# A change to a kernel

A Trainium2 kernel in Tile. Each change is traced through the code before it is run; then its result is given, and at the end why.

## The inputs

From the reference program:

~~~python
D_MODEL = 2048
BATCH = 1
SEQ = 256
DEPTH = 1
HEAD_DIM = 128
N_MEM = 256
GRID_W = 64
DIL_PAIRS = ((128, 1), (512, 4), (2048, 16))
A_HEADS_PER_GROUP = 2
A_HEADS = A_HEADS_PER_GROUP * len(DIL_PAIRS)
A_BLOCK = 64
B_Q_HEADS = 6
B_KV_HEADS = 2
B_QBLOCK = 128
ROPE_THETA = 10000.0
C_HEADS = 4
N_BRANCH = 3
REL_BUCKETS = 32
REL_MAX_DIST = 1024
D_FF = -(-8 * D_MODEL // (3 * 256)) * 256
EPS = 1e-6
NEG = -1e30
A_W = A_HEADS * HEAD_DIM
A_OUT_W = A_HEADS_PER_GROUP * HEAD_DIM
B_QW = B_Q_HEADS * HEAD_DIM
B_KVW = B_KV_HEADS * HEAD_DIM
C_W = C_HEADS * HEAD_DIM
IN_SPLITS = (A_W, A_W, A_W, B_QW, B_KVW, B_KVW, C_W, N_BRANCH * D_MODEL)
IN_W = sum(IN_SPLITS)
NSA_HEADS = 16
NSA_KV_GROUPS = 4
HEADS_PER_GROUP = NSA_HEADS // NSA_KV_GROUPS
NSA_WIDTH = NSA_HEADS * HEAD_DIM
KV_WIDTH = NSA_KV_GROUPS * HEAD_DIM
CMP_LEN = 32
CMP_STRIDE = 16
SLC_LEN = 64
SLC_TOP_N = 16
SLC_LOCAL = 2
FORCE_BONUS = 1e4
WINDOW = 512
WIN_Q_BLOCK = 128
SLC_Q_BLOCK = 32
LRU_WIDTH = 2048
def setup_inputs(seed=0):
    out = dict(first_inputs(seed))
    for name, value in second_inputs(seed + 1).items():
        if name != "x":
            out[name + "_2"] = value
    return out
def setup_inputs(seed=0):
    import zlib
    import numpy as np
    out = dict(_drawn_inputs(seed))
    spreads = {}
    factors = {'g_mix': 6.054,
     'g_qa': 8.0,
     'g_ka': 8.0,
     'g_qb': 8.0,
     'g_kb': 8.0,
     'g_mem': 8.0,
     'g_qc': 8.0,
     'g_kc': 8.0,
     'ada_b_2': 3.202,
     'norm1_g_2': 8.0,
     'cmp_pos_k_2': 8.0,
     'cmp_w1_k_2': 5.49,
     'cmp_w2_k_2': 5.489,
     'cmp_pos_v_2': 45.026,
     'lru_conv_b_2': 8.0,
     'lru_wa_2': 3.602,
     'lru_ba_2': 52.824,
     'lru_bi_2': 25.143,
     'norm2_g_2': 8.0,
     'ffn_conv_b_2': 27.75,
     'final_g_2': 7.397,
     'g_ffn': 2.787}
    for name, (base, spread) in spreads.items():
        noise = np.random.default_rng([zlib.crc32(name.encode()), seed]).standard_normal(out[name].shape)
        drawn = base * np.exp(spread * noise) if base else spread * noise
        out[name] = jnp.asarray(drawn.astype(out[name].dtype))
    for name, factor in factors.items():
        out[name] = (out[name] * factor).astype(out[name].dtype)
    return out
~~~

## The kernel

This version passes the check below. Parts that the changes do not touch are left out, as marked.

~~~python
import math
from collections import deque
from contextlib import ExitStack
import numpy as np
import concourse.bass as bass
import concourse.tile as tile
from concourse import mybir
from concourse._compat import with_exitstack
F32 = mybir.dt.float32
F32R = mybir.dt.float32r
AF = mybir.ActivationFunctionType
OP = mybir.AluOpType
AX = mybir.AxisListType
# ... lines 14 to 18 left out
HD = 128
# ... lines 20 to 23 left out
SCALE = 1.0 / math.sqrt(HD)
_V = {}
_o = 0
for _n, _w in (("g_mix", 16), ("g_mem", 16), ("g_ffn", 16), ("n1", 16), ("n2", 16), ("cw", 64), ("cb", 16),
# ... lines 28 to 32 left out
_C = {}
# ... lines 34 to 37 left out
NC_ = _o
NC0 = _C["cos"][0]
@with_exitstack
def block_kernel(ctx: ExitStack, tc: tile.TileContext, a: dict, out: bass.AP):
    nc = tc.nc
    V, A, PE, G, S = nc.vector, nc.scalar, nc.tensor, nc.gpsimd, nc.sync
    cp = ctx.enter_context(tc.tile_pool(name="cp", bufs=1))
    wp = ctx.enter_context(tc.tile_pool(name="wp", bufs=3))
    u4 = ctx.enter_context(tc.tile_pool(name="u4", bufs=30))
    sp = ctx.enter_context(tc.tile_pool(name="sp", bufs=4))
    ps = ctx.enter_context(tc.tile_pool(name="ps", bufs=8, space=PSUM))
    dp = ctx.enter_context(tc.tile_pool(name="dp", bufs=1, space=DRAM))
    ctx.enter_context(tc.manual_schedule())
    def bank():
        return ps.tile([128, 512], F32, name="bank", tag="bank")
    def u(dt=F32):
        return u4.tile([128, 1024], dt, name="u", tag="u")
    def small(w, nm):
        return sp.tile([128, w], F32, name=nm, tag=nm)
    def half():
# ... lines 58 to 65 stand in the diff
    V.tensor_copy(ones2, onesf)
    sqrt_w = cp.tile([128, 1], F32, name="sqrt_w")
    def vc(n, i=None, w=1):
        lo, hi = _V[n]
        return vec[:, lo:hi] if i is None else vec[:, lo + i:lo + i + w]
    def cc(n):
        lo, hi = _C[n]
        return con[:, lo:hi]
    ident = cc("ident")
    items = []
    def plan(name, lo=0, hi=None):
        ap = a[name]
        for i in range(lo, ap.shape[0] if hi is None else hi):
            items.append(("w", ap[i], ap.shape[2]))
    HALF1 = ((0, 24), (24, 44))
    HALF2 = ((0, 24), (24, 48))
# ... lines 82 to 91 stand in the diff
    plan("w_o")
    def plan_ffn(up, down, nh, halves):
        for lo, hi in halves:
            for m in range(lo, hi):
                plan(up, m, m + 1)
                plan(up, nh + m, nh + m + 1)
            for n in range(4):
                for kg in range(lo // 4, hi // 4):
                    i = n * (nh // 4) + kg
                    plan(down, i, i + 1)
    plan_ffn("ffn1_up", "ffn1_dn", 44, HALF1)
    plan("w2_k")
    plan("w2_v")
    plan("w2_g")
    plan("w2_q")
    plan("w2_m", 0, 16)
    for m in range(16):
        plan("w2_m", 32 + m, 33 + m)
        plan("proj_a", m, m + 1)
    plan("w2_m", 16, 32)
    for m in range(16):
        plan("w2_m", 48 + m, 49 + m)
        plan("proj_b", m, m + 1)
    plan("w_out")
    plan_ffn("ffn2_up", "ffn2_dn", 48, HALF2)
    ada = deque((j, k) for j in (0, 1, 3, 4, 2, 5) for k in range(16))
    seq = []
    for i, it in enumerate(items):
        seq.append(it)
        if i >= 10 and ada and (96 - len(ada)) * 4.0 <= i - 10:
            seq.append(("a",) + ada.popleft())
    assert not ada
    RAW, HL = 3, 5
    raw_t, split_t = {}, {}
    side = deque()
    st = {"dma": 0, "split": 0, "use": 0}
    ada_acc = {}
    c_act = cp.tile([128, 16], F32, name="c_act")
    def emit_dma(i):
        it = seq[i]
        r = wp.tile([128, 2048], F32, name="raw", tag="raw", bufs=RAW)
        if it[0] == "w":
            S.dma_start(r[:, :it[2]], it[1])
        else:
            S.dma_start(r, a["ada_w"][it[1] * 16 + it[2]])
        raw_t[i] = r
    def emit_split(i):
        it = seq[i]
        r = raw_t.pop(i)
        if it[0] == "w":
            hl = []
            for o in range(0, it[2], 1024):
# ... lines 144 to 147 left out
                V.tensor_tensor(l[:, :w], r[:, o:o + w], h[:, :w].bitcast(F32), op=OP.subtract)
                hl.append((h, l))
            split_t[i] = hl
        else:
# ... lines 152 to 154 left out
            for q in range(2):
                src = r[:, q * 1024:(q + 1) * 1024]
                if k == 0:
                    V.tensor_scalar(ada_acc[j][q], src, c_act[:, k:k + 1], None, op0=OP.mult)
                else:
                    V.scalar_tensor_tensor(ada_acc[j][q], src, c_act[:, k:k + 1], ada_acc[j][q],
                                           op0=OP.mult, op1=OP.add)
            if k == 15:
                side.extendleft(reversed(ada_row(j)))
    def prefetch(upto):
        while st["dma"] < min(len(seq), upto):
            emit_dma(st["dma"])
            st["dma"] += 1
    def advance(upto):
        while st["split"] <= min(upto, len(seq) - 1):
            prefetch(st["split"] + 1)
# ... lines 171 to 187 stand in the diff
                f = side.popleft()
                if f is not None:
                    f()
    def drain():
        while side:
            pump()
    def late(f):
        side.extend([None, f])
    def skew(units, lags):
        slots = []
        for s in range(len(units) + lags[-1]):
            fs = [units[s - g][k] for k, g in reversed(list(enumerate(lags))) if 0 <= s - g < len(units)]
            slots.append(lambda fs=fs: [f() for f in fs])
        return slots
    def ch(lst, k):
        return lst[k // 4][:, (k % 4) * 256:(k % 4) * 256 + 256]
    class Act:
# ... lines 205 to 211 left out
        def hi(self, k, t0=0, w=256):
            return self._at(self.h, k, t0, w)
        def lo(self, k, t0=0, w=256):
            return self._at(self.l, k, t0, w)
    def split_chunk(x, k, src):
        A.copy(x.hi(k), src)
        V.tensor_tensor(x.lo(k), src, x.hi(k).bitcast(F32), op=OP.subtract)
    def mm3_d(acc, w, off, x, k0, ks, start=True, stop=True):
        for k in ks:
            o = off + k * 128
            wh, wl = w[o // 1024]
            o %= 1024
            PE.matmul(acc, wh[:, o:o + 128], x.hi(k0 + k), start=start and k == ks[0], stop=False)
            PE.matmul(acc, wh[:, o:o + 128], x.lo(k0 + k), start=False, stop=False)
            PE.matmul(acc, wl[:, o:o + 128], x.hi(k0 + k), start=False, stop=stop and k == ks[-1])
    def gemm_d(x):
        w = get()
# ... lines 229 to 238 stand in the diff
    def gemm_t(x, nk, evac):
        accs = [bank(), bank()]
        for kg in range(nk // 4):
            wt = get()
            for t in range(2):
                for kc in range(4):
                    k = kg * 4 + kc
                    wh, wl = wt[kc // 2]
                    w = slice((kc % 2) * 512, (kc % 2) * 512 + 512)
                    PE.matmul(accs[t], x.hi(k, t * 128, 128), wh[:, w], start=k == 0, stop=False)
                    PE.matmul(accs[t], x.lo(k, t * 128, 128), wh[:, w], start=False, stop=False)
                    PE.matmul(accs[t], x.hi(k, t * 128, 128), wl[:, w], start=False, stop=k == nk - 1)
                if kg == nk // 4 - 1:
                    evac(t, accs[t])
            pump()
    def rstd_of(ssq, n, w):
        v = small(16, "rs_v")[:, :w]
        y = small(16, "rs_y")[:, :w]
        z = small(16, "rs_z")[:, :w]
        V.tensor_scalar(v, ssq, 1.0 / n, EPS, op0=OP.mult, op1=OP.add)
        V.reciprocal(y, v)
        A.activation(y, y, AF.Sqrt)
        V.tensor_tensor(z, y, y, op=OP.mult)
        V.tensor_tensor(z, z, v, op=OP.mult)
        V.tensor_scalar(z, z, -0.5, 1.5, op0=OP.mult, op1=OP.add)
        r = small(16, "rs_r")[:, :w]
        V.tensor_tensor(r, y, z, op=OP.mult)
        return r
# ... lines 267 to 270 left out
    def square(p, n, t, x):
        sq = sp.tile([128, 512], F32, name="sq", tag="w512", bufs=2)
        A.activation(sq, part(x, n, t), AF.Square, accum_out=p[:, 4 * t + n:4 * t + n + 1])
    def row_rstd(p):
        s = small(2, "ssq2")
        V.tensor_reduce(s, p.rearrange("p (t n) -> p t n", t=2), axis=AX.X, op=OP.add)
        return rstd_of(s, D, 2)
    def bcast_T(r, rb):
        b = bank()
        for t in range(2):
            dg = sp.tile([128, 128], F32, name="dg", tag="dg", bufs=1)
            V.tensor_scalar(dg, ident, r[:, t:t + 1], None, op0=OP.mult)
            PE.matmul(b[:, t * 128:t * 128 + 128], onesf, dg, start=True, stop=True)
        V.tensor_copy(rb, b[:, :256])
    def rows_T(x, k):
        b = bank()
        for c in range(2):
            for t in range(2):
                o = ((k + c) % 8) * 128
                PE.transpose(b[:, c * 256 + t * 128:c * 256 + t * 128 + 128], x[t][(k + c) // 8][:, o:o + 128], ident)
# ... lines 291 to 301 stand in the diff
            src = b[:, c * 256:c * 256 + 256]
            g = gain[:, k + c:k + c + 1]
            if c == 0:
                V.tensor_scalar(ch(ft, k + c), src, g, None, op0=OP.mult)
            else:
                A.activation(ch(ft, k + c), src, AF.Identity, scale=g)
    def scale_shift(xt, ft, k, rb, shift):
        f = ch(ft, k)
        s = shift[:, k:k + 1]
        (G if k % 3 == 2 else V).tensor_tensor(f, f, rb, op=OP.mult)
        A.activation(xt.hi(k), f, AF.Identity, bias=s)
        V.scalar_tensor_tensor(xt.lo(k), f, s, xt.hi(k).bitcast(F32), op0=OP.add, op1=OP.subtract)
    def load_rows(src):
        x = [[u(), u()], [u(), u()]]
        for hf in range(2):
            for t in range(2):
                S.dma_start(x[t][hf], src[t * 128:(t + 1) * 128, hf * 1024:(hf + 1) * 1024])
# ... lines 319 to 321 left out
    def ada_row(j):
        d = []
        def split():
            for q in range(2):
# ... lines 326 to 328 left out
                V.tensor_tensor(l, acc, h.bitcast(F32), op=OP.subtract)
                d.append((h, l))
        def total():
            for q in range(2):
# ... lines 333 to 335 left out
                for n in range(2):
                    b = bank()
# ... lines 338 to 340 left out
                    V.tensor_tensor(r[0:1, s], r[0:1, s], b[0:1, :], op=OP.add)
                cols[j] = grow[j:j + 1, :]
                G.dma_start(grow[j:j + 1, q * 1024:(q + 1) * 1024], r[0:1, :])
        return [split, None, total]
    def load_cols(j):
        r = cp.tile([128, 16], F32, name=f"mod{j}")
        G.dma_start(r, bass.AP(tensor=cols[j].tensor, offset=cols[j].offset, ap=[[1, 128], [128, 16]]))
        return r
    def load_bcast(src):
        r = [u(), u()]
        for q in range(2):
            S.dma_start(r[q], bass.AP(tensor=src.tensor, offset=src.offset + q * 1024, ap=[[0, 128], [1, 1024]]))
        return r
    def modulation(js, jc, gain):
        sh, sc = load_cols(js), load_cols(jc)
        V.scalar_tensor_tensor(sc, sc, 1.0, gain, op0=OP.add, op1=OP.mult)
        return sh, sc
    mem = load_rows(a["mem"])
    prefetch(RAW)
    xin = load_rows(a["x"])
    memT, xT = Act(), Act()
    for k in range(0, 16, 2):
        gain_T(mem, memT, k, vc("g_mem"))
    p_mem, p_x = small(8, "ssq8"), small(8, "ssq8")
    advance(0)
    for n in range(4):
        for t in range(2):
            square(p_mem, n, t, mem)
    r_mem = cp.tile([128, 2], F32, name="r_mem")
    r_x = cp.tile([128, 2], F32, name="r_x")
# ... lines 371 to 385 stand in the diff
        G.dma_start(cs[:, :512], a["con"][:, NC0:NC0 + 512])
        for i, nm in enumerate(("qb", "kb")):
            src = a["g_" + nm]
            g = cs[:, 512 + i * 128:640 + i * 128]
            G.dma_start(g, bass.AP(tensor=src.tensor, offset=src.offset, ap=[[0, 128], [1, 128]]))
            c_ = r[:, i * 512:i * 512 + 256].rearrange("p (t d) -> p t d", t=2)
            s_ = r[:, i * 512 + 256:i * 512 + 512].rearrange("p (t d) -> p t d", t=2)
            for t in range(2):
                co = cs[:, t * 128:(t + 1) * 128]
                sn = cs[:, 256 + t * 128:256 + (t + 1) * 128]
                V.tensor_tensor(c_[:, t, :], co, g, op=OP.mult)
                V.tensor_tensor(s_[:, t, 0:128:2], sn[:, 0:128:2], g[:, 1:128:2], op=OP.mult)
                V.tensor_tensor(s_[:, t, 1:128:2], sn[:, 1:128:2], g[:, 0:128:2], op=OP.mult)
            rope[nm] = (c_, s_)
    btile = []
    def bias1():
# ... lines 402 to 405 left out
        G.dma_start(tab, a["rel_bias"])
        G.dma_start(hot[:32, :512], a["hot"])
        G.dma_start(hot[:6, 512:1024], a["dil"])
        G.dma_start(bs[:, 512:640], a["con"][:, _C["rev"][0]:_C["rev"][1]])
        fws = []
        def go():
            bb = bank()
            PE.matmul(bb[:6, :], tab, hot[:32, :512], start=True, stop=True)
            V.tensor_tensor(bs[:6, :512], bb[:6, :], hot[:6, 512:1024], op=OP.add)
            G.dma_start(scr, bs[:6, :512])
            for i in range(3):
                fw = u()
                fws.append(fw)
                for q in range(2):
                    G.dma_start(fw[:, q * 384:q * 384 + 384],
                                bass.AP(tensor=scr.tensor, offset=scr.offset + (2 * i + q) * 512,
                                        ap=[[1, 128], [1, 384]]))
        def flip(i):
            bt = u()
            btile.append(bt)
            for q in range(2):
                b = bank()
                PE.matmul(b[:, :384], bs[:, 512:640], fws[i][:, q * 384:q * 384 + 384], start=True, stop=True)
                V.tensor_copy(bt[:, q * 384:q * 384 + 384], b[:, :384])
        side.extend([go, None, None, None] + [lambda i=i: flip(i) for i in range(3)])
    stores = {}
    VN = {"va": 6, "vb": 2, "vc": 4}
# ... lines 433 to 442 left out
    def proj_heads(x, r, cols):
        t4 = None if all(kd in VN for kd, _ in cols) else u()
        def evac(t, acc):
            if t4 is None:
                for i, (kd, h) in enumerate(cols):
                    A.activation(tmj(kd, VN[kd], t, h), acc[:, i * 128:i * 128 + 128], AF.Identity,
                                 scale=r[:, t:t + 1])
                return
            A.activation(t4[:, t * 512:t * 512 + 512], acc, AF.Identity, scale=r[:, t:t + 1])
            if t == 1:
                after()
        def after():
            w = [i for i, (kd, _) in enumerate(cols) if kd not in VN]
            for i, (kd, h) in enumerate(cols):
                if kd in VN:
                    for t in range(2):
                        A.copy(tmj(kd, VN[kd], t, h), t4[:, t * 512 + i * 128:t * 512 + i * 128 + 128])
            i0, n = w[0], len(w)
# ... lines 461 to 490 stand in the diff
                for q, i in enumerate(w[p:p + 2]):
                    for t in range(2):
                        PE.transpose(b[:, q * 256 + t * 128:q * 256 + t * 128 + 128],
                                     t4[:, t * 512 + i * 128:t * 512 + i * 128 + 128], ident)
                for q, i in enumerate(w[p:p + 2]):
                    kd, h = cols[i]
                    sc = {"qa": gsc[:, 0:1], "ka": vc("gka"), "qb": SCALE, "kb": 1.0,
                          "qc": gsc[:, 1:2], "kc": vc("gkc")}[kd]
                    A.activation(dm(kd, h), b[:, q * 256:q * 256 + 256], AF.Identity, scale=sc)
        gemm_t(x, 16, evac)
    oT1 = Act()
    def softmax(S_ap, P_ap, n):
        nm = small(8, "nm")
        l = small(8, "l")
        V.tensor_reduce(nm[:, :n], S_ap, axis=AX.X, op=OP.max, negate=True)
        for i in range(n):
            A.activation(P_ap[:, i], S_ap[:, i], AF.Exp, bias=nm[:, i:i + 1], accum_out=l[:, i:i + 1])
        V.reciprocal(l[:, :n], l[:, :n])
        for i in range(n):
            V.tensor_scalar(P_ap[:, i], P_ap[:, i], l[:, i:i + 1], None, op0=OP.mult)
    def unit_plain(qn, h, kn, kh, vn, xk):
        d = {}
        def s1():
            b = bank()
# ... lines 515 to 517 left out
            softmax(b.rearrange("p (t k) -> p t k", t=2), d["p"][:, :512].rearrange("p (t k) -> p t k", t=2), 2)
        def s2():
            b = bank()
# ... lines 521 to 525 left out
        def s3():
            b = bank()
            for kt in range(2):
                PE.matmul(b[:, :256], tmj(vn, VN[vn], kt, kh), d["p"][:, 512 + kt * 256:768 + kt * 256],
                          start=kt == 0, stop=kt == 1)
            split_chunk(oT1, xk, b[:, :256])
        return [s1, s2, s3]
    def unit_a(j):
        d = {}
        def s1():
            d["s"] = [u(), u()]
            for gi in range(3):
                h = 2 * gi + j
                b = bank()
                for t in range(2):
                    PE.matmul(b[:, t * 256:t * 256 + 256], dm("qa", h, t * 128, 128), dm("ka", h),
                              start=True, stop=True)
                for t in range(2):
# ... lines 544 to 552 stand in the diff
                b = bank()
                for kt in range(2):
                    for t in range(2):
                        PE.transpose(b[:, kt * 256 + t * 128:kt * 256 + t * 128 + 128],
                                     d["s"][t][:, gi * 256 + kt * 128:gi * 256 + kt * 128 + 128], ident)
                o = (gi % 2) * 512
                V.tensor_copy(d["p"][gi // 2][:, o:o + 512], b)
        def s3():
            b = bank()
            for gi in range(3):
                for kt in range(2):
                    o = (gi % 2) * 512 + kt * 256
# ... lines 565 to 578 stand in the diff
    for c in range(8):
        if c == 1:
# ... lines 581 to 595 stand in the diff
        acc = gemm_d(xT)
        t = half()
# ... lines 598 to 621 stand in the diff
        w = get()
        for i in range(4):
            m = 4 * g + i
            V.tensor_tensor(gt[i], gt[i], branch(w, i, 4, 8), op=OP.mult)
            V.tensor_tensor(gt[i], gt[i], ch(mg, m), op=OP.add)
            split_chunk(mT, m, gt[i])
    x1 = load_rows(a["x"])
    x1T = Act()
    p1 = cp.tile([128, 8], F32, name="p1")
# ... lines 631 to 643 stand in the diff
            warm_sqrt()
        gemm_t(mT, 16, lambda t, acc, n=n: fin_o(n, t, acc))
    rb1 = cp.tile([128, 256], F32, name="rb1")
    def ffn(first, nh, halves, up, act, finish):
        for lo, hi in halves:
            hid = Act()
            for m in range(lo, hi):
                g = act(m)
                split_chunk(hid, m - lo, g)
                pump()
            for n in range(4):
# ... lines 655 to 661 stand in the diff
        g, v = half(), half()
        V.tensor_tensor(g, ag, rb1, op=OP.mult)
        A.activation(g, g, AF.Silu)
        if m:
            av = gemm_d(x1T)
        V.tensor_tensor(v, av, rb1, op=OP.mult)
        V.tensor_tensor(g, g, v, op=OP.mult)
        return g
    p2 = cp.tile([128, 8], F32, name="p2")
    x2d = dp.tile([256, D], F32, name="x2d")
    f2 = [None] * 4
    late_m = {}
    def early(x, ft, p, gain, n, t):
        square(p, n, t, x)
        if t == 1:
            ft[n] = u()
            for k in (4 * n, 4 * n + 2):
                f = lambda k=k: gain_store(x, ft, k, gain)
                if n < 3:
                    late(f)
                else:
                    f()
    def fin1(last, n, t, acc):
        V.tensor_tensor(part(x1, n, t), part(x1, n, t), acc, op=OP.add)
        if last:
            if n == 0 and t == 0:
                late_m["1"] = modulation(0, 1, vc("n1"))
            early(x1, f2, p2, late_m["1"][1], n, t)
            if n == 2 and t == 1:
                warm_sqrt()
    ffn(x1T, 44, HALF1, "ffn1", act1, fin1)
    def finish_norm(p, ft, shift, rb):
        bcast_T(row_rstd(p), rb)
# ... lines 695 to 700 stand in the diff
        for hf in range(2):
            G.dma_start(x2d[t * 128:(t + 1) * 128, hf * 1024:(hf + 1) * 1024], x1[t][hf])
    kall = [u() for g in range(4)]
    kcT, vcT = u(), u()
    cmpu = u()
    vcmp = cmpu[:16, 0:512].rearrange("p (g f) -> p g f", g=4)
    w2t = cmpu[:, 512:768]
    A.dma_start(w2t, a["cmp_w2"])
    def cmp_steps(nm):
        d = {"w": {}}
        src = kcT if nm == "k" else vcT
        pos = vc("pk") if nm == "k" else vc("pv")
        def load(i):
            w = u()
            A.dma_start(w, a["cmp_w1"][(0 if nm == "k" else 4) + i])
            d["w"][i] = w
        def prep():
            d["b"] = [u(), u()]
            for i in range(2):
                V.tensor_tensor(d["b"][i].rearrange("p (g l) -> p g l", l=16), src.rearrange("p (g l) -> p g l", l=16),
                                pos[:, None, i * 16:i * 16 + 16].to_broadcast([128, 64, 16]), op=OP.add)
            load(0)
            load(1)
        def run(i):
            if i == 0:
                d["acc"] = bank()
            w = d["w"].pop(i)
# ... lines 728 to 734 left out
            if i == 3:
                hs = half()
                A.activation(hs[:63, :128], d["acc"][:63, :128], AF.Gelu_apprx_tanh)
                d["hs"] = hs
        def fin1():
            b = bank()
            PE.transpose(b[:, :63], d["hs"][:63, :128], ident[:63, :63])
            A.copy(d["hs"][:, 128:191], b[:, :63])
        def fin2():
            ht = d["hs"][:, 128:191]
            b = bank()
# ... lines 746 to 757 left out
    for nm in ("kc", "vc", "ks", "kw"):
        for g in range(4):
            if nm == "kc" and g == 0:
                pair.extend(gemm_d2(hT))
            acc = pair.popleft() if pair else gemm_d(hT)
            if nm in ("kc", "vc"):
# ... lines 764 to 769 left out
            pump()
        if nm == "kc":
            side.extend(cmp_steps("k"))
        if nm == "vc":
            side.extend(cmp_steps("v"))
    vs, vw = u(), u()
    for dst in (vs, vw):
        gemm_t(hT, 16, lambda t, acc, dst=dst: A.copy(dst[:, t * 512:t * 512 + 512], acc))
    gates = cp.tile([128, 2, 48], F32, name="gates")
    gd = half()
    A.activation(gd[:48], gemm_d(hT)[:48], AF.Sigmoid)
    def gates_T():
        b = bank()
# ... lines 783 to 785 left out
    qT = [u() for _ in range(4)]
    oT = Act()
    def unit_nsa(h):
        g = h // 4
        d = {}
        def s1():
            ka = kall[g]
            b0, b1, b2 = bank(), bank(), bank()
            q0, q1 = ch(qT, h)[:, 0:128], ch(qT, h)[:, 128:256]
# ... lines 795 to 799 left out
            V.tensor_tensor(s[:, 0:272], b0[:, :272], cc("m0"), op=OP.add)
            V.tensor_tensor(s[:, 272:544], b1[:, :272], cc("m1"), op=OP.add)
            V.tensor_tensor(s[:, 544:800], b2[:, :256], cc("m0")[:, :256], op=OP.add)
            nm, l, f = small(8, "nm"), small(8, "l"), small(8, "f")
            nv = nm[:, :6].rearrange("p (t b) -> p t b", t=2)
            V.tensor_reduce(nv[:, 0, 1:3], s[:, 0:256].rearrange("p (b k) -> p b k", b=2), axis=AX.X, op=OP.max,
                            negate=True)
            blk = s[:, 272:272 + 2 * 272].rearrange("p (c x) -> p c x", c=2)
            for b_ in range(2):
                V.tensor_reduce(nv[:, 1, 1 + b_:2 + b_], blk[:, :, b_ * 128:b_ * 128 + 128], axis=AX.XY, op=OP.max,
                                negate=True)
            V.tensor_reduce(nv[:, :, 0], s[:, 0:544].rearrange("p (t x) -> p t x", t=2)[:, :, 256:272],
                            axis=AX.X, op=OP.max, negate=True)
# ... lines 813 to 822 left out
        def s2():
# ... lines 824 to 828 left out
            for b_ in range(2):
                b = bank()
# ... lines 831 to 838 left out
        def s3():
            p, c = d["p"], d["c"]
            b = bank()
# ... lines 842 to 849 left out
        return [s1, s2, s3]
    side.append(gates_T)
    for m in range(16):
        acc = gemm_d(hT)
        A.activation(ch(qT, m), acc, AF.Identity, scale=SCALE)
        if m == 3:
            side.extend(skew([unit_nsa(h) for h in range(16)], (0, 1, 2)))
        pump()
# ... lines 858 to 861 left out
    def log_sigmoid():
        e_, z_, z2, pl = (small(16, x) for x in ("rs_v", "rs_y", "rs_z", "rs_r"))
        A.activation(e_, vc("lam"), AF.Abs)
        A.activation(e_, e_, AF.Exp, scale=-1.0)
        V.tensor_scalar(z_, e_, 2.0, None, op0=OP.add)
        V.reciprocal(z_, z_)
        V.tensor_tensor(z_, z_, e_, op=OP.mult)
        V.tensor_tensor(z2, z_, z_, op=OP.mult)
        V.memset(pl, 1.0 / 17)
        for i in (15, 13, 11, 9, 7, 5, 3, 1):
            V.tensor_tensor(pl, pl, z2, op=OP.mult)
            V.tensor_scalar(pl, pl, 1.0 / i, None, op0=OP.add)
        V.tensor_tensor(pl, pl, z_, op=OP.mult)
        V.tensor_scalar(e_, vc("lam"), 0.0, None, op0=OP.min)
        V.scalar_tensor_tensor(pl, pl, -2.0, e_, op0=OP.mult, op1=OP.add)
        V.tensor_scalar(lsa, pl, 8.0, None, op0=OP.mult)
        V.tensor_scalar(lst, pl, -4.0, None, op0=OP.mult)
    log_sigmoid()
    uu = [u() for _ in range(4)]
    for m in range(16):
        acc = gemm_d(hT)
        dst = ch(uu, m)
        w = lambda j: vec[:, _V["cw"][0] + j * 16 + m:_V["cw"][0] + j * 16 + m + 1]
        A.activation(dst, acc, AF.Identity, bias=vc("cb", m), scale=w(3))
        for j in (2, 1, 0):
            s = 3 - j
            V.scalar_tensor_tensor(dst[:, s:256], acc[:, 0:256 - s], w(j), dst[:, s:256], op0=OP.mult, op1=OP.add)
        pump()
    drain()
# ... lines 891 to 895 left out
    def lru_unit(q):
        d = {}
        def gate(which, pr):
            w = wai[q]
            b = bank()
# ... lines 901 to 903 left out
            for i in (2 * pr, 2 * pr + 1):
                A.activation(d["ri"][which][:, i * 256:i * 256 + 256], b[:, (i % 2) * 256:(i % 2) * 256 + 256],
                             AF.Sigmoid, bias=vc("ba" if which == 0 else "bi", 4 * q + i))
        def s1():
# ... lines 908 to 910 left out
        def s2():
# ... lines 912 to 914 left out
            for i in range(4):
                s = slice(i * 256, i * 256 + 256)
                A.activation(d["v"][:, s], d["ri"][0][:, s], AF.Tanh, scale=lst[:, 4 * q + i:4 * q + i + 1])
            V.tensor_tensor(uu[q], uu[q], d["ri"][1], op=OP.mult)
        def s3():
            r = d["ri"][0]
            for i in range(4):
                s = slice(i * 256, i * 256 + 256)
                A.activation(r[:, s], r[:, s], AF.Exp, scale=lsa[:, 4 * q + i:4 * q + i + 1])
            V.scalar_tensor_tensor(uu[q], r, 1.0, uu[q], op0=OP.add, op1=OP.mult)
        def s4():
            A.activation(d["v"], d["v"], AF.Sqrt, bias=tiny)
        def s5():
            V.tensor_tensor(d["v"], d["v"], uu[q], op=OP.mult)
            for i in range(4):
                s = slice(i * 256, i * 256 + 256)
                V.tensor_tensor_scan(uu[q][:, s], d["ri"][0][:, s], d["v"][:, s], 0.0, op0=OP.mult, op1=OP.add)
        return [s1, s2, s3, s4, s5]
    for q in range(4):
        side.append(lambda q=q: lru_load(q))
        side.append(None)
        side.extend(lru_unit(q))
    merged = [u() for _ in range(4)]
    for m in range(16):
        acc = gemm_d(hT)
        g = half()
        A.activation(g, acc, AF.Sigmoid)
        pump()
        acc = gemm_d(oT)
        V.tensor_tensor(ch(merged, m), g, acc, op=OP.mult)
        pump()
    drain()
    oB = Act()
    for m in range(16):
        acc = gemm_d(hT)
        g = half()
        A.activation(g, acc, AF.Gelu_apprx_tanh)
        V.tensor_tensor(g, g, ch(uu, m), op=OP.mult)
        split_chunk(oB, m, g)
        pump()
    mT2 = Act()
    for m in range(16):
        acc = gemm_d(hT)
        g = half()
        A.activation(g, acc, AF.Sigmoid)
        acc = gemm_d(oB)
        V.tensor_tensor(g, g, acc, op=OP.mult)
        V.tensor_tensor(g, g, ch(merged, m), op=OP.add)
        split_chunk(mT2, m, g)
        pump()
    drain()
    x3 = load_rows(x2d)
    g1 = load_bcast(cols[2])
    sh2, sc2 = modulation(3, 4, vc("n2"))
    f3 = [None] * 4
    p3 = cp.tile([128, 8], F32, name="p3")
    def add_gated(x, g, n, t, acc):
        f = sp.tile([128, 512], F32, name="agf", tag="w512", bufs=2)
        V.tensor_tensor(f, acc, g[n // 2][:, (n % 2) * 512:(n % 2) * 512 + 512], op=OP.mult)
        V.tensor_tensor(part(x, n, t), part(x, n, t), f, op=OP.add)
# ... lines 975 to 977 left out
    for n in range(4):
        if n == 3:
            drain()
            warm_sqrt()
        gemm_t(mT2, 16, lambda t, acc, n=n: fin_out(n, t, acc))
# ... lines 983 to 986 left out
    def act2(m):
        f0 = _V["fw"][0]
        w = lambda j: vec[:, f0 + j * 48 + m:f0 + j * 48 + m + 1]
        ag, av = gemm_d2(x3T) if m == 0 else (gemm_d(x3T), None)
        g = half()
        A.activation(g, ag, AF.Identity, bias=vc("fb", m), scale=w(2))
        V.scalar_tensor_tensor(g[:, 1:256], ag[:, 0:255], w(1), g[:, 1:256], op0=OP.mult, op1=OP.add)
        V.scalar_tensor_tensor(g[:, 2:256], ag[:, 0:254], w(0), g[:, 2:256], op0=OP.mult, op1=OP.add)
        A.activation(g, g, AF.Gelu_apprx_tanh)
        if av is None:
            av = gemm_d(x3T)
        V.tensor_tensor(g, g, av, op=OP.mult)
        return g
    def fin2(last, n, t, acc):
        add_gated(x3, g2, n, t, acc)
        if last:
            square(p4, n, t, x3)
# ... lines 1004 to 1009 left out
    for hf in range(2):
        for t in range(2):
            if t == 0:
                A.activation(x3[t][hf], x3[t][hf], AF.Identity, scale=r[:, t:t + 1])
            else:
                V.tensor_scalar(x3[t][hf], x3[t][hf], r[:, t:t + 1], None, op0=OP.mult)
            S.dma_start(out[0, t * 128:(t + 1) * 128, hf * 1024:(hf + 1) * 1024], x3[t][hf])
# ... lines 1017 to 1029 left out
def _constants():
    con = np.zeros((128, NC_), np.float32)
    con[:, :128] = np.eye(128, dtype=np.float32)
# ... lines 1033 to 1036 left out
    cf = np.repeat(cos, 2, axis=1)
    sf = np.stack([-sin, sin], axis=-1).reshape(256, 128)
    lo = _C["cos"][0]
    con[:, lo:lo + 256] = cf.reshape(2, 128, 128).transpose(1, 0, 2).reshape(128, 256)
    lo = _C["sin"][0]
    con[:, lo:lo + 256] = sf.reshape(2, 128, 128).transpose(1, 0, 2).reshape(128, 256)
# ... lines 1043 to 1047 left out
    lo = _C["rev"][0]
    con[:, lo:lo + 128] = np.eye(128, dtype=np.float32)[::-1]
    lo = _C["m0"][0]
    con[:, lo:lo + 272] = np.concatenate([tri, tri, cmask(p)], 1)
    lo = _C["m1"][0]
    con[:, lo + 256:lo + 272] = cmask(p + 128)
# ... lines 1054 to 1063 left out
    return con, hot, dil
def _layout(inp):
    f = {k: np.asarray(v) for k, v in inp.items()}
    con, hot, dil = _constants()
# ... lines 1068 to 1072 left out
    vec = np.concatenate([
        _cols(f["g_mix"]), _cols(f["g_mem"]), _cols(f["g_ffn"]), _cols(f["norm1_g_2"]), _cols(f["norm2_g_2"]),
# ... lines 1075 to 1083 left out
    return {
        "x": f["x"][0], "mem": f["mem"][0], "con": con, "hot": hot, "dil": dil, "vec": vec,
        "rel_bias": f["rel_bias"], "g_qb": f["g_qb"], "g_kb": f["g_kb"],
        "w_mem": _b_tiles(f["w_mem_kv"][0]), "w_in_b": _b_tiles(f["w_in"][0][:, :4096]),
        "w_gt": _a_tiles(f["w_in"][0][:, 4096:]),
        "w_br_a": _group(_a_tiles(f["w_br_a"][0]), 8), "w_br_b": _group(_a_tiles(f["w_br_b"][0]), 2),
# ... lines 1090 to 1115 left out
~~~

## The check

Each version is built for the chip and then run in the instruction-level simulator with its race detector on. The run must end, and the outputs must be finite and agree with the reference within bounds. A version can fail by a data race, a semaphore race, a deadlock, NaN or inf, wrong values, a read of memory that it has not written, or a refusal by the build. The simulator fills memory that was never written with NaN and refuses most reads of bytes that still belong to an earlier tile. Tile gives a tile its slot at its first write; tiles of one tag take their slots in the order in which the code first writes them, while other ready work may be reordered; a deadlock over slots is found when the kernel is built. The race detector takes semaphore waits and drains, with what follows from them, as order. Queue order serves between TensorE's matmuls and transposes, except in the row-tile case below; on another engine it does not order a compute instruction's write after an earlier compute instruction's read, whatever the distance. It also counts as data races, when nothing orders them, two engines on one PSUM bank and 32-partition quadrant, reads included; two matmuls from different row tiles of one tiling mode into one bank and quadrant; and two Pool instructions in which different Q7 cores both read or both write the same 16 partitions, the cores being counted from each operand's start partition. A wait on an engine's compute instruction covers its earlier compute instructions. Most reads of SBUF or PSUM bytes last written under another tensor's name are refused, padding included.

## Change 1, to the kernel above

~~~diff
--- before.py
+++ after.py
@@ -58,8 +58,9 @@
         return sp.tile([128, 256], F32, name="half", tag="half", bufs=8)
     con = cp.tile([128, NC0], F32, name="con")
     vec = cp.tile([128, NV], F32, name="vec")
-    G.dma_start(con, a["con"][:, :NC0])
-    G.dma_start(vec, a["vec"])
+    S.dma_start(con[:, :128], a["con"][:, :128])
+    S.dma_start(vec, a["vec"])
+    G.dma_start(con[:, 128:], a["con"][:, 128:NC0])
     onesf = cp.tile([128, 128], F32, name="onesf")
     V.memset(onesf, 1.0)
     ones2 = cp.tile([128, 128], F32R, name="ones2")
@@ -82,10 +83,9 @@
     plan("w_mem")
     plan("w_in_b")
     plan("w_gt", 0, 16)
-    for g in range(8):
-        plan("w_gt", 16 + 2 * g, 18 + 2 * g)
-        plan("w_br_b", g, g + 1)
     plan("w_br_a")
+    plan("w_gt", 16, 32)
+    plan("w_br_b")
     for g in range(4):
         plan("w_gt", 32 + 4 * g, 36 + 4 * g)
         plan("w_br_c", g, g + 1)
@@ -171,17 +171,18 @@
             emit_split(st["split"])
             st["split"] += 1
             prefetch(st["split"] + RAW)
+    def advance_w(n):
+        j = st["use"]
+        while j < len(seq) and n:
+            advance(j)
+            n -= seq[j][0] == "w"
+            j += 1
     def get():
+        advance_w(2)
         while seq[st["use"]][0] == "a":
             st["use"] += 1
-        i = st["use"]
         st["use"] += 1
-        n, j = 0, i
-        while j < len(seq) and n <= 1:
-            advance(j)
-            n += seq[j][0] == "w"
-            j += 1
-        return split_t.pop(i)
+        return split_t.pop(st["use"] - 1)
     def pump(n=1):
         for _ in range(n):
             if side:
@@ -229,10 +230,12 @@
         acc = bank()[:, :256]
         mm3_d(acc, w, 0, x, 0, range(16))
         return acc
-    def gemm_d2(x):
+    def gemm_d2(x, at12=None):
         w0, w1 = get(), get()
         a0, a1 = bank()[:, :256], bank()[:, :256]
         for k in range(16):
+            if k == 12 and at12:
+                at12()
             mm3_d(a0, w0, 0, x, 0, range(k, k + 1), start=k == 0, stop=k == 15)
             mm3_d(a1, w1, 0, x, 0, range(k, k + 1), start=k == 0, stop=k == 15)
         return a0, a1
@@ -291,11 +294,13 @@
         return b
     def gain_T(x, xt, k, gain):
         b = rows_T(x, k)
+        g = [gain[:, k + c:k + c + 1] for c in range(2)]
+        src = [b[:, c * 256:c * 256 + 256] for c in range(2)]
         for c in range(2):
-            src = b[:, c * 256:c * 256 + 256]
-            g = gain[:, k + c:k + c + 1]
-            A.activation(xt.hi(k + c), src, AF.Identity, scale=g)
-            V.scalar_tensor_tensor(xt.lo(k + c), src, g, xt.hi(k + c).bitcast(F32), op0=OP.mult, op1=OP.subtract)
+            A.activation(xt.hi(k + c), src[c], AF.Identity, scale=g[c])
+        for c in range(2):
+            V.scalar_tensor_tensor(xt.lo(k + c), src[c], g[c], xt.hi(k + c).bitcast(F32),
+                                   op0=OP.mult, op1=OP.subtract)
     def gain_store(x, ft, k, gain):
         b = rows_T(x, k)
         for c in range(2):
@@ -371,15 +376,11 @@
     rb_x = cp.tile([128, 256], F32, name="rb_x")
     V.tensor_copy(r_mem, row_rstd(p_mem))
     def x_norm():
-        for n in range(4):
-            for t in range(2):
-                square(p_x, n, t, xin)
         V.tensor_copy(r_x, row_rstd(p_x))
         bcast_T(r_x, rb_x)
     rope = {}
     gsc = cp.tile([128, 2], F32, name="gsc")
     def make_rope():
-        A.activation(c_act, vc("c"), AF.Silu)
         V.tensor_scalar(gsc[:, 0:1], vc("gqa"), SCALE, None, op0=OP.mult)
         V.tensor_scalar(gsc[:, 1:2], vc("gqc"), SCALE, None, op0=OP.mult)
         cs, r = u(), u()
@@ -461,30 +462,33 @@
             tv = t4.rearrange("p (t h d) -> p t h d", t=2, h=4)
             sq = u()
             sv = sq.rearrange("p (t h d) -> p t h d", t=2, h=4)
-            ss = small(16, "hs")[:, :2 * n]
-            ssv = ss.rearrange("p (t h) -> p t h", t=2)
-            for t in range(2):
-                V.tensor_tensor(sv[:, t, :n], tv[:, t, i0:i0 + n], tv[:, t, i0:i0 + n], op=OP.mult)
-            V.tensor_reduce(ssv, sv[:, :, :n], axis=AX.X, op=OP.add)
-            rh = rstd_of(ss, HD, 2 * n)
-            rv = rh.rearrange("p (t h) -> p t h", t=2)
-            for t in range(2):
-                V.tensor_tensor(tv[:, t, i0:i0 + n], tv[:, t, i0:i0 + n],
-                                rv[:, t, :, None].to_broadcast([128, n, 128]), op=OP.mult)
+            d = {}
+            def sums():
+                ss = small(16, "hs")[:, :2 * n]
+                for t in range(2):
+                    V.tensor_tensor(sv[:, t, :n], tv[:, t, i0:i0 + n], tv[:, t, i0:i0 + n], op=OP.mult)
+                V.tensor_reduce(ss.rearrange("p (t h) -> p t h", t=2), sv[:, :, :n], axis=AX.X, op=OP.add)
+                d["r"] = rstd_of(ss, HD, 2 * n).rearrange("p (t h) -> p t h", t=2)
+            def scale():
+                for t in range(2):
+                    V.tensor_tensor(tv[:, t, i0:i0 + n], tv[:, t, i0:i0 + n],
+                                    d["r"][:, t, :, None].to_broadcast([128, n, 128]), op=OP.mult)
             rn = [i for i in w if cols[i][0] in ("qb", "kb")]
-            if rn:
+            def turn(t):
                 c_, s_ = rope[cols[rn[0]][0]]
                 j0, m = rn[0], len(rn)
-                for t in range(2):
-                    y = tv[:, t, j0:j0 + m]
-                    z = sv[:, t, j0:j0 + m]
-                    V.tensor_tensor(z[:, :, 0:128:2], y[:, :, 1:128:2],
-                                    s_[:, t, None, 0:128:2].to_broadcast([128, m, 64]), op=OP.mult)
-                    V.tensor_tensor(z[:, :, 1:128:2], y[:, :, 0:128:2],
-                                    s_[:, t, None, 1:128:2].to_broadcast([128, m, 64]), op=OP.mult)
-                    V.tensor_tensor(y, y, c_[:, t, None, :].to_broadcast([128, m, 128]), op=OP.mult)
-                    V.tensor_tensor(y, y, z, op=OP.add)
-            late(lambda: trans(w))
+                y = tv[:, t, j0:j0 + m]
+                z = sv[:, t, j0:j0 + m]
+                V.tensor_tensor(z[:, :, 0:128:2], y[:, :, 1:128:2],
+                                s_[:, t, None, 0:128:2].to_broadcast([128, m, 64]), op=OP.mult)
+                V.tensor_tensor(z[:, :, 1:128:2], y[:, :, 0:128:2],
+                                s_[:, t, None, 1:128:2].to_broadcast([128, m, 64]), op=OP.mult)
+                V.tensor_tensor(y, y, c_[:, t, None, :].to_broadcast([128, m, 128]), op=OP.mult)
+                V.tensor_tensor(y, y, z, op=OP.add)
+            side.extend([sums, scale])
+            if rn:
+                side.extend([lambda: turn(0), lambda: turn(1)])
+            side.append(lambda: trans(w))
         def trans(w):
             for p in range(0, len(w), 2):
                 b = bank()
@@ -544,9 +548,9 @@
                     o = (h % 2) * 384 + (1 - t) * 128
                     V.tensor_tensor(d["s"][t][:, gi * 256:gi * 256 + 256], b[:, t * 256:t * 256 + 256],
                                     btile[h // 2][:, o:o + 256], op=OP.add)
-            for t in range(2):
-                sv = d["s"][t][:, :768].rearrange("p (o k) -> p o k", o=1)
-                softmax(sv, sv, 1)
+        def sm(t):
+            sv = d["s"][t][:, :768].rearrange("p (o k) -> p o k", o=1)
+            softmax(sv, sv, 1)
         def s2():
             d["p"] = [u(), u()]
             for gi in range(3):
@@ -565,14 +569,16 @@
                     PE.matmul(b[:, :256], tmj("va", 6, kt, 2 * gi + j), d["p"][gi // 2][:, o:o + 256],
                               start=gi == 0 and kt == 0, stop=gi == 2 and kt == 1)
             split_chunk(oT1, j, b[:, :256])
-        return [s1, s2, s3]
-    side.append(make_rope)
+        return [s1, lambda: sm(0), lambda: sm(1), s2, s3]
+    side.append(lambda: A.activation(c_act, vc("c"), AF.Silu))
     for k in range(0, 16, 4):
         side.append(lambda k=k: [gain_T(xin, xT, k, vc("g_mix")), gain_T(xin, xT, k + 2, vc("g_mix"))])
     proj_heads(memT, r_mem, [("kc", i) for i in range(4)])
+    for t in range(2):
+        side.append(lambda t=t: [square(p_x, n, t, xin) for n in range(4)])
     side.append(x_norm)
+    side.append(make_rope)
     proj_heads(memT, r_mem, [("vc", i) for i in range(4)])
-    drain()
     order = ([("qa", i) for i in range(6)] + [("ka", i) for i in range(6)] + [("va", i) for i in range(6)]
              + [("qb", i) for i in range(6)] + [("kb", i) for i in range(2)] + [("vb", i) for i in range(2)]
              + [("qc", i) for i in range(4)])
@@ -581,15 +587,45 @@
             bias1()
         proj_heads(xT, r_x, order[4 * c:4 * c + 4])
         if c == 4:
-            side.extend([None] + skew([unit_a(0), unit_a(1)], (0, 2, 3)))
+            side.extend(unit_a(0) + unit_a(1) + [lambda: done.add("a")])
     units = [unit_plain("qb", h, "kb", h // 3, "vb", 2 + h) for h in range(6)]
     units += [unit_plain("qc", h, "kc", h, "vc", 8 + h) for h in range(4)]
-    side.extend(skew(units, (0, 2, 3)))
-    ga1 = [u() for _ in range(4)]
+    units[5][2] = lambda f=units[5][2]: [f(), done.add("b")]
+    side.extend(skew(units, (0, 1, 2)))
+    done = set()
+    def until(step):
+        while step not in done:
+            pump()
+    def branch(w, i, nk, k0):
+        acc = bank()[:, :256]
+        mm3_d(acc, w, i * nk * 128, oT1, k0, range(nk))
+        return acc
     mg = [u() for _ in range(4)]
+    gb1 = [u() for _ in range(4)]
     for m in range(16):
-        acc = gemm_d(xT)
-        V.tensor_tensor(ch(ga1, m), acc, rb_x, op=OP.mult)
+        V.tensor_tensor(ch(mg, m), gemm_d(xT), rb_x, op=OP.mult)
+        pump()
+    until("a")
+    for i in range(4):
+        A.activation(mg[i], mg[i], AF.Sigmoid)
+    for g in range(2):
+        w = get()
+        for i in range(8):
+            m = 8 * g + i
+            V.tensor_tensor(ch(mg, m), ch(mg, m), branch(w, i, 2, 0), op=OP.mult)
+        pump()
+    for m in range(16):
+        V.tensor_tensor(ch(gb1, m), gemm_d(xT), rb_x, op=OP.mult)
+        pump()
+    until("b")
+    for g in range(8):
+        if g % 2 == 0:
+            A.activation(gb1[g // 2], gb1[g // 2], AF.Sigmoid)
+        w = get()
+        for i in range(2):
+            m = 2 * g + i
+            V.tensor_tensor(ch(gb1, m), ch(gb1, m), branch(w, i, 6, 2), op=OP.mult)
+            V.tensor_tensor(ch(mg, m), ch(mg, m), ch(gb1, m), op=OP.add)
         pump()
     drain()
     def gate1(m):
@@ -598,24 +634,6 @@
         V.tensor_tensor(t, acc, rb_x, op=OP.mult)
         A.activation(t, t, AF.Sigmoid)
         return t
-    def branch(w, i, nk, k0):
-        acc = bank()[:, :256]
-        mm3_d(acc, w, i * nk * 128, oT1, k0, range(nk))
-        return acc
-    for g in range(8):
-        gt = [gate1(m) for m in (2 * g, 2 * g + 1)]
-        if g == 2:
-            for i in range(4):
-                A.activation(ga1[i], ga1[i], AF.Sigmoid)
-        w = get()
-        for i in range(2):
-            V.tensor_tensor(ch(mg, 2 * g + i), gt[i], branch(w, i, 6, 2), op=OP.mult)
-    for g in range(2):
-        w = get()
-        for i in range(8):
-            m = 8 * g + i
-            V.tensor_tensor(ch(ga1, m), ch(ga1, m), branch(w, i, 2, 0), op=OP.mult)
-            V.tensor_tensor(ch(mg, m), ch(mg, m), ch(ga1, m), op=OP.add)
     mT = Act()
     for g in range(4):
         gt = [gate1(4 * g + i) for i in range(4)]
@@ -631,13 +649,11 @@
     def fin_o(n, t, acc):
         V.tensor_tensor(part(x1, n, t), part(x1, n, t), acc, op=OP.add)
         square(p1, n, t, x1)
-        if t == 1:
-            for k in (4 * n, 4 * n + 2):
-                f = lambda k=k: gain_T(x1, x1T, k, vc("g_ffn"))
-                if n < 3:
-                    late(f)
-                else:
-                    f()
+        if t == 1 and n < 3:
+            late(lambda: x1_chunks(n))
+    def x1_chunks(n):
+        for k in (4 * n, 4 * n + 2):
+            gain_T(x1, x1T, k, vc("g_ffn"))
     for n in range(4):
         if n == 3:
             drain()
@@ -655,7 +671,7 @@
                 gemm_t(hid, hi - lo, lambda t, acc, n=n: finish(lo > 0, n, t, acc))
     def act1(m):
         if m == 0:
-            ag, av = gemm_d2(x1T)
+            ag, av = gemm_d2(x1T, lambda: x1_chunks(3))
             bcast_T(row_rstd(p1), rb1)
         else:
             ag = gemm_d(x1T)
@@ -695,6 +711,8 @@
         xt = Act()
         for k in range(16):
             scale_shift(xt, ft, k, rb, shift)
+            if k == 3:
+                advance_w(2)
         return xt
     hT = finish_norm(p2, f2, late_m["1"][0], half())
     for t in range(2):
~~~

### Trace

1. The diff, in order.
- `con`/`vec` loads: `con[:, :128]` and `vec` move to S; `con[:, 128:]` stays on G.
- `plan`: `w_br_a` now follows `w_gt` 0–15, then `w_gt` 16–31, then `w_br_b`.
- `get` is rebuilt on `advance_w(2)`.
- `gemm_d2` gains a hook before k=12.
- `gain_T`: both A writes, then both V writes, on one bank.
- `x_norm` loses its squares, `make_rope` its Silu; both become side items.
- `after` is split into `sums`, `scale`, `turn`, `trans` (tag `u`, smalls `hs`, `rs_*`).
- `unit_a` gets `sm` steps; the start-up `drain()` goes.
- Branches a and b are reordered with `mg`, `gb1`, `done`, `until`.
- `x1_chunks(3)` moves into `gemm_d2`; `finish_norm` calls `advance_w(2)`.

2. Constants. `ident` is columns 0–127 (`con[:, :128] = np.eye`), inside S's part; the parts are disjoint and together cover NC0 columns. Both are ordinary DMAs to a tracked tile, so readers get semaphore waits. No byte of `con` goes unwritten.

3. Does each `get()` still receive its own matrix? w_mem gives 8 gets (two `gemm_t` of four), w_in_b 32, the `mg` loop items 40–55, br_a two (56, 57), the `gb1` loop 58–73, br_b eight (74–81). `_group(...,8)` makes 16/8=2 and `_group(...,2)` makes 8. The consumers run in that order. In `get`, `advance_w(2)` advances through "a" items up to the second "w"; the skip then lands on the first of those, and `split_t.pop(st["use"] - 1)` takes it. The old loop also stopped after two "w" items. Indices agree.

4. Is `c_act` written before an ada split reads it? The first ada entry follows item 10. Silu is the first side entry and is popped by the first pump, in item 0's `gemm_t`. It precedes.

5. With `drain()` removed, does c=0 read `r_x` or `xT` too early? Queue: Silu, four gain items. The kc projection pops three, its evac adds `sums, scale, trans`, its fourth pump pops one: left are gain k=12, sums, scale, trans. Two squares, `x_norm` and `make_rope` are appended. The vc projection pops the first four. At c=0 kg 0, 1, 2 pop square, square, `x_norm`; only at kg=3 does `evac` read `r[:, t:t+1]`. Could an ada row jump the queue by `extendleft`? Row 0's sixteenth entry needs 60 <= i-10, item 70, far later. `r_x` is written exactly one step ahead, and all `xT` chunks were written in the vc projection.

6. `gsc` and `rope`: `make_rope` is c=0's fourth pop, before c=0's `sums` and `trans`. Readers follow.

7. Can `done.add("a")` run before `done = set()`? Queue lengths: after c=0, 3; bias1 adds 7, c=1 ends at 9; c=2 at 8; c=3 (va only) at 4; c=4 pops three, adds five, pops one, ends at 5. Eleven entries are then added. c=5–7 pump 12 times: five c=4 entries and seven `unit_a` entries (through unit 1's `sm(0)`). The marker is the sixteenth, so it runs in the `mg` loop, after the assignment. No unbound name.

8. Dependencies of the units. `qa`/`ka` transposes and the flips are popped before `unit_a(0)`; `va` is copied at evac time. `sm` follows `s1` and precedes `s2`. In the `mg` loop pops at m=0..3 are sm(1), s2, s3, marker; m=4–8 the c=5 entries, m=9–13 the c=6 ones, m=14, 15 c=7's sums and scale. br_a's first pump gives c=7's trans, its second slot 0 of the skew. The plain units therefore see finished qb, kb, qc. Slot k runs at `gb1` m=k-1; unit 5's s3 is slot 7, m=6. Thus `until("b")` ends, and oT1 chunks 0–7 precede their branches; chunks 8–11 finish at slot 11, before `drain()`.

9. Do deferred `t4`/`sq` tiles exhaust the 30 `u` slots? The shapes of `stores` and `Act` are left out; taking 1024-column tiles, the worst place is c=7 kg=0–2: xT 8, kc 1, vc 1, rope r 1, qa 2, ka 2, va 2, btile 3, qb 1, vb 1, t4 of c=5 and c=6 2: 24. `ua0.s2` adds s 2 and p 2: 28. `ua0.s3` has p 2 and oT1 2: 28. `ua1.s1` has oT1 2 and s 2: 28. If the unseen `ada_acc` also takes two, 30. After `ua1.s1`, qa, ka and btile (7) have had their last reads, so t4 of c=7 and `mg[0]` fit easily. The `gb1` loop: xT 8, kc and vc 2, qb at most 2, kb, vb, qc 3, oT1 4, mg 4, gb 2, p at most 3: at most 28 for these at m=4, before kb goes. The printed lines show no overrun, though the margin is narrow.

10. Smalls. `rs_r` lives from `sums` to `scale`, adjacent entries, with four buffers; `nm` and `l` live within one softmax. `tv`, `sv`, `rn`, `n`, `i0` belong to each `after` call, so the closures do not mix. No overwrite.

11. Does the k=12 hook deadlock? The second `get` splits item i+2. With HL=5 slots of 1024 columns, w0 and w1 take four, i+2's first half the fifth, and its second half waits for w0's first half. That is last read at k=7, before the hook. PE reaches k=11 on x1T chunks 0–11, which `drain()` at n=3 guarantees are emitted; then V passes its split and performs the hook's `lo` writes. The transposes use banks apart from a0 and a1: two accumulators plus two. The accumulation groups sit in separate banks, so as the Trainium skill's PSUM page says, clearing of `has_written` stays within its own bank. x1 chunks 12–15 are final, `fin_o` n=3 having run. This wait resolves.

12. `gain_T` reordering: A and V read one bank, and V reads A's `hi`. Tile serializes engines on a bank, and the data dependence orders the rest. `advance_w(2)` in `finish_norm` splits two items, four slots, whose previous users are already emitted; the following `get` adds none. Ada rows keep their item positions. Nothing is left unordered.

13. Arithmetic: `mg` becomes sigmoid(gate a)·a, then `gb1`·b is added, then branch c; each gate is multiplied by `rb_x` before Sigmoid. Branch strides are 2·128 for eight and 6·128 for two, as before. V reads one PSUM operand each time. Values are unchanged but for summation order.

14. Weighing: no certain fault appears. The riskiest new access is c=0's read of `r_x`, closed by `side.append(x_norm)` being popped at kg=2; next is the `u` count in step 9, which rests partly on unseen allocations. The forecast is that the version passes.

Verdict before the run: it passes the check (chance of passing: 83 in 100).

### Result

The version passed the check.

## Why change 1 passed

A near version read memory that it had not written, or went out of bounds:

~~~text
RuntimeError: Attempt to read data for sbuf tensor c_act_84 (id: 11) accessed memory that's uninitialized
~~~

From that version to this one:

~~~diff
--- before.py
+++ after.py
@@ -382,5 +382,4 @@
     gsc = cp.tile([128, 2], F32, name="gsc")
     def make_rope():
-        A.activation(c_act, vc("c"), AF.Silu)
         V.tensor_scalar(gsc[:, 0:1], vc("gqa"), SCALE, None, op0=OP.mult)
         V.tensor_scalar(gsc[:, 1:2], vc("gqc"), SCALE, None, op0=OP.mult)
@@ -572,4 +571,5 @@
             split_chunk(oT1, j, b[:, :256])
         return [s1, lambda: sm(0), lambda: sm(1), s2, s3]
+    side.append(lambda: A.activation(c_act, vc("c"), AF.Silu))
     for k in range(0, 16, 4):
         side.append(lambda k=k: [gain_T(xin, xT, k, vc("g_mix")), gain_T(xin, xT, k + 2, vc("g_mix"))])
~~~

The easiest place to break is `c_act`. It is now written by its own side entry, while its readers are placed by the weight lookahead. The test `i >= 10 and ada and (96 - len(ada)) * 4.0 <= i - 10` puts the first "a" entry right after item 10. `advance_w(2)` in the `get()` for item 10 passes it on the way to a second "w" and emits `V.tensor_scalar(ada_acc[j][q], src, c_act[:, k:k + 1], ...)`. Items 0–7 are `w_mem`, so item 10 is the third get of c=0.

In this version the Silu is the first side entry and is popped by the pump of item 0, long before.

The near version kept it inside `make_rope`, which the change queues after two squares and `x_norm`. Its queue has no Silu entry, so the kc projection leaves three entries, the vc projection pops those and the first square, and c=0 pops square, `x_norm`, `make_rope`. The third pump follows the get of item 10, which has already emitted the split, so the read is emitted before the write. The message names `c_act`, not the reader; the reader is likely that `V.tensor_scalar`. The deciding rule is the checker's refusal of unwritten bytes, stated by the message; the order comes from the code. Before the change, `side.append(make_rope)` stood first in the queue and protected the read.

On a chip. No chip run of this version is shown, and a pass in the simulator leaves that open.

The trace in hindsight. The forecast was right. Step 4 decided it: the first ada entry follows item 10, and Silu leaves the queue in item 0's `gemm_t`. It did not say at which get the split is emitted, which is the get of item 10. Two statements were false, without effect on the verdict. Step 5 says that all `xT` chunks were written in the vc projection, but chunks 0–11 are written in the kc projection and only 12–15 in the vc one. Step 12 says that `advance_w(2)` in `finish_norm` splits two items, four slots, but the last `get` before it has already split the first of them, so only one item, two slots, is newly split. Recounted and agreeing: the queue of step 5, the lengths 3, 9, 8, 4, 5 of step 7, and item 70 for row 0's sixteenth entry. Step 9 rested on left-out shapes and on a guess about `ada_acc`; the pass settles that the `u` slots suffice at build. Step 11 used `HL` although the split's allocation lines are left out; the pass settles that no deadlock arises there.

To carry over. When a change moves work later in a side queue, check every write inside the moved function against readers driven by another counter, here the split lookahead, and count pumps against gets up to the first such read.
